# A change to a kernel

A Trainium2 kernel in raw Bass. Each change is traced through the code before it is run; then its result is given, and at the end why.

## The inputs

From the reference program:

~~~python
D_MODEL = 1024
BATCH = 1
SEQ = 512
DEPTH = 1
GRID_W = 64
CTX_LEN = 256
D_CONV = 512
CONV_W = 3
D_RWKV = 512
HEAD_SIZE = 64
N_RWKV_HEADS = D_RWKV // HEAD_SIZE
D_MIX = D_CONV + D_RWKV
D_DECAY_LORA = 64
D_AAA_LORA = 64
D_GATE_LORA = 128
COL_SIZES = (D_CONV, D_CONV, D_CONV, D_RWKV, D_RWKV, D_RWKV, D_GATE_LORA, D_DECAY_LORA, D_DECAY_LORA, D_AAA_LORA, D_AAA_LORA)
COL_SPLITS = (512, 1024, 1536, 2048, 2560, 3072, 3200, 3264, 3328, 3392)
D_IN_PROJ = 3 * D_CONV + 3 * D_RWKV + D_GATE_LORA + 2 * D_DECAY_LORA + 2 * D_AAA_LORA
N_KEYS = 128
N_EXPERTS = N_KEYS * N_KEYS
PEER_HEADS = 8
PEER_TOPK = 16
D_QUERY = 256
D_HALF = D_QUERY // 2
PEER_CHUNK = 128
NORM_EPS = 1e-6
LNX_EPS = 64e-5
kernel_name = 'hybrid_conv_rwkv7_peer_dit_layer'
_drawn_inputs = setup_inputs
def setup_inputs(seed: int = 0) -> dict:
    key = jax.random.key(seed)
    ks = jax.random.split(key, 25)
    L, D = DEPTH, D_MODEL
    def nrm(k, shape, s):
        return jax.random.normal(k, shape, jnp.float32) * s
    return {
        'x': nrm(ks[0], (BATCH, SEQ, D), 1.0),
        'c': nrm(ks[1], (BATCH, D), 1.0),
        'ctx': nrm(ks[2], (BATCH, CTX_LEN, D), 1.0),
        'c_ctx': nrm(ks[3], (D,), 1.0),
        'w_mod': nrm(ks[4], (L, D, 6 * D), 0.5 * D ** -0.5),
        'b_mod': nrm(ks[5], (L, 6 * D), 0.01),
        'norm_gains': 1.0 + nrm(ks[6], (L, 4, D), 0.05),
        'w_in': nrm(ks[7], (L, D, D_IN_PROJ), D ** -0.5),
        'w_out': nrm(ks[8], (L, D_MIX, D), D_MIX ** -0.5),
        'conv_w': nrm(ks[9], (L, CONV_W, D_CONV), CONV_W ** -0.5),
        'tshift_mu': jax.random.uniform(ks[10], (L, 2, 3, D_RWKV), jnp.float32, 0.0, 0.5),
        'decay_w0': jax.random.uniform(ks[11], (L, 2, D_RWKV), jnp.float32, -6.0, 0.0),
        'decay_w2': nrm(ks[12], (L, 2, D_DECAY_LORA, D_RWKV), 0.5 * D_DECAY_LORA ** -0.5),
        'iclr_a0': nrm(ks[13], (L, 2, D_RWKV), 0.5),
        'iclr_a2': nrm(ks[14], (L, 2, D_AAA_LORA, D_RWKV), 0.5 * D_AAA_LORA ** -0.5),
        'gate_w2': nrm(ks[15], (L, D_GATE_LORA, D_RWKV), D_GATE_LORA ** -0.5),
        'k_k': 0.85 + nrm(ks[16], (L, D_RWKV), 0.05),
        'k_a': 1.0 + nrm(ks[17], (L, D_RWKV), 0.05),
        'r_k': nrm(ks[18], (L, N_RWKV_HEADS, HEAD_SIZE), 0.1),
        'lnx_g': 1.0 + nrm(ks[19], (L, D_RWKV), 0.05),
        'lnx_b': nrm(ks[20], (L, D_RWKV), 0.01),
        'peer_wq': nrm(ks[21], (L, D, PEER_HEADS * D_QUERY), D ** -0.5),
        'peer_subkeys': nrm(ks[22], (L, PEER_HEADS, 2, N_KEYS, D_HALF), D_HALF ** -0.5),
        'peer_u': nrm(ks[23], (L, N_EXPERTS, D), D ** -0.5),
        'peer_v': nrm(ks[24], (L, N_EXPERTS, D), D ** -0.5),
    }
def setup_inputs(seed=0):
    import zlib
    import numpy as np
    out = dict(_drawn_inputs(seed))
    spreads = {}
    factors = {'lnx_b': 5.396}
    for name, (base, spread) in spreads.items():
        noise = np.random.default_rng([zlib.crc32(name.encode()), seed]).standard_normal(out[name].shape)
        drawn = base * np.exp(spread * noise) if base else spread * noise
        out[name] = __import__('jax').numpy.asarray(drawn.astype(out[name].dtype))
    for name, factor in factors.items():
        out[name] = (out[name] * factor).astype(out[name].dtype)
    return out
~~~

## The kernel

This version passes the check below. Parts that the changes do not touch are left out, as marked.

~~~python
import concourse.bass as bass
from concourse import mybir
from contextlib import ExitStack
F32 = mybir.dt.float32
U32 = mybir.dt.uint32
ALU = mybir.AluOpType
ACT = mybir.ActivationFunctionType
AX = mybir.AxisListType
P = 128
D = 1024
KT = D // P
T = 512
TC = 256
TT = T + TC
NT = T // P
NTC = TC // P
GRID = 64
DH = 64
PAIRS = 4
# ... lines 20 to 23 left out
MOD_SLABS = [(0, 256), (256, 512), (768, 512), (1280, 512), (1792, 256)]
# ... lines 25 to 29 left out
TOPK = 16
# ... lines 31 to 33 left out
NCAND = sum(m * w for _, m, w in ROWS)
(MP_R, MP_K, MP_V, MN_R, MN_K, MN_V, W0_F, W0_B, A0_F, A0_B, K_K, K_A, R_K, LNX_G, LNX_B,
 CV0, CV1, CV2) = range(18)
NPAR = 18
# ... lines 38 to 50 left out
def _layer(nc, stack, x, c, ctx_in, c_ctx, w_mod, b_mod, norm_gains, w_in, w_out, conv_w, tshift_mu,
# ... lines 52 to 56 left out
    psum_all = stack.enter_context(nc.psum_tensor("banks", [P, 8 * 512], F32))
    psum = [psum_all[:, 512 * i:512 * i + 512] for i in range(8)]
    class Cut:
        def __init__(self, at, end=ARENA):
            self.at, self.end = at, end
        def __call__(self, *shape):
# ... lines 63 to 70 left out
            elif len(shape) == 3:
                a = a.rearrange("p (a b c) -> p a b c", b=shape[1], c=shape[2])
            elif len(shape) == 4:
# ... lines 74 to 78 left out
    ident = keep(P)
    xn = keep(NT, D)
    head_ones = keep(P)
    mix_diag = keep(P)
    par = keep(PAIRS + 1, NPAR)
# ... lines 84 to 95 left out
    ctxn = cut(NTC, D)
    wm = [cut(KT, w) for _, w in MOD_SLABS[:-1]]
    modrow = cut(2 * D)
    prow = cut(P)
    prow2 = cut(P)
    xs = cut(NTC + NT, D)
    pcolA = cut(P)
# ... lines 103 to 112 left out
    wm.append(cut(KT, MOD_SLABS[-1][1]))
# ... lines 114 to 159 left out
    QQ = [cut(2, NB * P) for _ in range(2)]
# ... lines 161 to 164 left out
    LE0, LO0, SV0 = (cut(2, NB * P) for _ in range(3))
    IK0 = cut(2, NB, P)
    LE1, LO1, SV1 = (cut(2, NB * P) for _ in range(3))
# ... lines 168 to 172 left out
    LE2, LO2, SV2 = (cut(2, NB * P) for _ in range(3))
# ... lines 174 to 270 left out
    latents_loaded = [sem(f"latents_loaded{i}") for i in range(NT)]
    context_loaded = [sem(f"context_loaded{i}") for i in range(NTC)]
    wmod_loaded = [sem(f"wmod_loaded{i}") for i in range(len(MOD_SLABS))]
    constants_made = sem("constants_made")
    silu_made = sem("silu_made")
    part_pick_made = sem("part_pick_made")
    params_transposed = sem("params_transposed")
    param_columns_made = sem("param_columns_made")
    mod_products = sem("mod_products")
    mod_rows_moved = sem("mod_rows_moved")
# ... lines 281 to 284 left out
    normed_rows = sem("normed_rows")
    rows_transposed = sem("rows_transposed")
# ... lines 287 to 377 left out
    expert_weights = sem("expert_weights")
    weight_diagonals = sem("weight_diagonals")
    experts_added = sem("experts_added")
    h2_current = sem("h2_current")
    final_scalar = sem("final_scalar")
    final_vector = sem("final_vector")
    output_stored = sem("output_stored")
    passed = sem("waits_passed")
    block = stack.enter_context(nc.Block())
    x_v = x[0].rearrange("(t p) d -> t p d", p=P)
    ctx_v = ctx_in[0].rearrange("(t p) d -> t p d", p=P)
    wmod_v = w_mod[0].rearrange("(p k) n -> p k n", k=KT)
    win_v = w_in[0].rearrange("(k p) n -> p k n", p=P)
    def credit(engine, semaphore, n):
        engine.sem_inc(semaphore, n)
    def apart(engine):
        engine.sem_inc(passed, 1)
    W1, W2 = [psum[0], psum[2]], [psum[1], psum[3]]
    C1, C2 = psum[4], psum[5]
    B = [psum[6], psum[7]]
    ORDER = [[0, 1, 2], [0, 2, 1]]
    ITEMS = [[0, 1, 2, 3], [3, 2, 1, 0]]
    FP = {"g": 1, "nT": 2, "bkT": 3, "vT": 4}
    FS = {"m": 1, "bk": 2, "v": 3}
    FV = {"ge": 1, "go": 2}
    BP = {"a0": 1, "z0": 2, "a1": 3, "t0": 4, "x1": 5, "q": 6}
    BS = {"x0": 1, "q": 2}
    BV = {"a0": 1, "z0": 2, "a1": 3, "x1": 4}
    NFP, NFS, NFV, NBP, NBS, NBV = (len(t) for t in (FP, FS, FV, BP, BS, BV))
    SUB_STEPS = 2 * (SUB - 2) + 2
    NBLK = 3 * PAIRS
    def bcast(m, rows, cols):
        w = cols.stop - cols.start
        return m[rows, cols].unsqueeze(1).broadcast_to([rows.stop - rows.start, NB, w])
# ... lines 412 to 418 stand in the diff
            do(m, m + 2 if m + 2 < NBLK else None, m - 1 if m else None)
        tail()
    def head_step(g, k):
        return 6 * g + k + (1 if g >= 3 else 0)
    def head_rows(g):
        if g < 3:
            return ysum[:, g], ysum[:, 3]
        x = [slice(0, 2), slice(2, NXC)][g - 3]
        return ysum[:, 3, x], head_squares[:, x]
    def head_stats(g, i):
        n = [NXC, NXC, NXC, 2, NXC - 2][g]
        return gn_stats[:, 16 * g + 8 * i:16 * g + 8 * i + n]
    def spread_stats(g, i):
        a = head_stats(g, i)
        return a.unsqueeze(2).broadcast_to([P, a.shape[1], DH])
    def sum_heads(dve, g):
        y, _ = head_rows(g)
        nc.vector.tensor_reduce(head_stats(g, 0), y, AX.X, ALU.add).then_inc(head_norm_vector, 1)
        dve.wait_ge(head_norm_vector, head_step(g, 1))
        nc.vector.tensor_scalar(head_stats(g, 0), head_stats(g, 0), 1.0 / DH, None, ALU.mult).then_inc(head_norm_vector, 1)
    def center_heads(dve, g):
        y, _ = head_rows(g)
        dve.wait_ge(head_norm_vector, head_step(g, 2))
        nc.vector.tensor_tensor(y, y, spread_stats(g, 0), ALU.subtract).then_inc(head_norm_vector, 1)
    def square_heads(act, g):
        y, squares = head_rows(g)
        act.wait_ge(head_norm_vector, head_step(g, 3))
        nc.scalar.activation(squares, y, ACT.Square).then_inc(head_norm_scalar, 1)
    def sum_squares(dve, g):
        _, squares = head_rows(g)
        dve.wait_ge(head_norm_scalar, 2 * g + 1)
        nc.vector.tensor_reduce(head_stats(g, 1), squares, AX.X, ALU.add).then_inc(head_norm_vector, 1)
    def root_heads(act, g):
        act.wait_ge(head_norm_vector, head_step(g, 4))
        nc.scalar.activation(head_stats(g, 1), head_stats(g, 1), ACT.Sqrt, bias=eps[:, 2:3], scale=1.0 / DH).then_inc(head_norm_scalar, 1)
    def scale_heads(dve, g):
        y, _ = head_rows(g)
# ... lines 456 to 478 left out
    def sync4(sp, conv_load):
# ... lines 480 to 532 left out
        def do(m, nxt, chain):
# ... lines 534 to 548 left out
            if m == NBLK - 2:
                for d in range(2):
                    sp.wait_ge(front_products[d], NFP * NBLK)
                for t in range(NT):
# ... lines 553 to 630 left out
    def pool4(pool):
# ... lines 632 to 635 left out
        def identities(k):
            for rows in (LOW, HIGH):
                placed[0] += 1
                nc.gpsimd.tensor_copy(IK[k][rows, :, :, rows], ident[rows, rows].unsqueeze(1).unsqueeze(1).broadcast_to(
                    [DH, 2, NB, DH])).then_inc(identities_placed, 1)
                pool.wait_ge(identities_placed, placed[0])
        S = slice(0, 8 * 2 * NB)
# ... lines 643 to 703 left out
    def scalar4(act, conv_copy):
        def copies(mm, i, which):
# ... lines 706 to 715 left out
            elif (cb, i) == (2, 3):
# ... lines 717 to 813 left out
    def vector4(dve, conv_rows):
# ... lines 815 to 879 left out
        def do(m, nxt, chain):
# ... lines 881 to 912 left out
            elif 0 < p < PAIRS - 1 and b == 2:
# ... lines 914 to 930 left out
    def tensor4(pe, conv_product):
# ... lines 932 to 979 left out
        def turn_pair(p, nxt):
            pe.wait_ge(head_norm_vector, head_step(p, 6))
            pe.wait_ge(front_scalar[0], NFS * NBLK if nxt is None else NFS * nxt + FS["bk"])
            for t in range(4):
                m = nc.tensor.transpose(W2[0][:, P * t:P * t + P], two_chunks(p, t), ident)
# ... lines 985 to 995 left out
        def head_turns(bank, left, s):
            four(lambda i: by_head(lambda rows: bank[rows, DH * i:DH * i + DH], lambda rows: left[rows, i],
                                   lambda rows: ident[rows, rows]), s)
# ... lines 999 to 1012 left out
        def turn_inputs(m, d):
            four(lambda i: nc.tensor.transpose(W2[d][:, P * i:P * i + P], BKs[m % 2][:, d, i], ident), front_products[d])
            pe.wait_ge(values_loaded[d], 16 * m + 16)
            pe.wait_ge(front_scalar[d], NFS * m + FS["m"])
            four(lambda i: nc.tensor.transpose(W1[d][:, P * i:P * i + P], VSs[:, d, i], ident), front_products[d])
# ... lines 1018 to 1113 left out
    def sync5(sp):
# ... lines 1115 to 1140 left out
        sp.wait_ge(mixer_output, NT)
# ... lines 1142 to 1186 left out
    def square_rows(act, t):
        act.wait_ge(norm1_vector, 4 * t + 3)
        nc.scalar.activation(norm_row(t), xn[:, t, :], ACT.Square, accum_out=stats5[:, 4 * t + 2:4 * t + 3]).then_inc(norm1_scalar, 1)
        act.wait_ge(norm1_scalar, 4 * t + 3)
        nc.scalar.activation(stats5[:, 4 * t + 3:4 * t + 4], stats5[:, 4 * t + 2:4 * t + 3], ACT.Sqrt, bias=eps[:, 0:1],
                             scale=1.0 / D).then_inc(norm1_scalar, 1)
# ... lines 1193 to 1229 left out
    def scalar5(act):
# ... lines 1231 to 1249 left out
        square_rows(act, 0)
# ... lines 1251 to 1257 left out
        move_tiles(PAIRS - 1, slice(1, NT), psum[1][:, 0:3 * P]).then_inc(y_moved, 1)
# ... lines 1259 to 1297 left out
    def turn_rows(pe, t):
        for h in range(2):
            if t == 0:
                pe.wait_ge(h2_rows, 2 * h + 2)
            for k in range(4):
                m = nc.tensor.transpose(psum[h][:, P * k:P * k + P], norm_row(t)[:, P * (4 * h + k):P * (4 * h + k) + P], ident)
# ... lines 1304 to 1307 left out
    def tensor5(pe):
        def subkeys(b):
            if b == 2:
                pe.wait_ge(subkeys_moved, 1)
            elif b == 3:
                pe.wait_ge(y_moved, 2 * PAIRS)
            for i in range(4):
                m = nc.tensor.transpose(psum[SUBKEY_BANKS[b]][:, P * i:P * i + P], skn[:, 4 * b + i], ident)
            m.then_inc(subkeys_transposed, 1)
        def queries(h):
# ... lines 1318 to 1321 left out
            elif h == 1:
                pe.wait_ge(wq_low, 48)
            elif h == 4:
# ... lines 1325 to 1343 left out
        nc.tensor.transpose(psum[4][:, 0:P], two_chunks(PAIRS - 1, 0), ident).then_inc(y_transposed, 1)
# ... lines 1345 to 1362 left out
        for t in range(1, NT):
            m = nc.tensor.transpose(psum[1][:, P * (t - 1):P * t], two_chunks(PAIRS - 1, t), ident)
# ... lines 1365 to 1379 left out
    NSL = TOPK
    FROM_SBUF = 3
    V_LAG = 4
    LAST_HEAD = NT * HEADS - 1
# ... lines 1384 to 1386 left out
    PRODUCTS = NSL * LAST_HEAD + len(MULTIPLIED)
# ... lines 1388 to 1393 left out
    def tiles6(engine, body, tail):
        for t in range(NT):
# ... lines 1396 to 1402 left out
    def sync6(sp):
        for t in range(NT - 1):
            sp.wait_ge(final_vector, 4 * t + 8)
            sp.dma_start(out_v[t], out_tile).then_inc(output_stored, 16)
        for h in range(2):
            sp.wait_ge(final_vector, 4 * (NT - 1) + 7 + 2 * h)
            sp.dma_start(out_v[NT - 1][:, 512 * h:512 * h + 512], out_tile[:, 512 * h:512 * h + 512]).then_inc(output_stored, 16)
        sp.wait_ge(output_stored, 16 * NT + 32)
    def pool6(pool):
        def gather(kind, g, hi, j, first):
            ring, table, sems, used = [(u_ring, peer_u[0], u_rows, dots), (v_ring, peer_v[0], v_rows, experts_added)][kind]
            if not (first and hi == 0 and j < RING):
                pool.wait_ge(used, NSL * g + j + 1 - RING)
# ... lines 1416 to 1418 left out
        def body(t, first):
            for h in range(HEADS):
# ... lines 1421 to 1425 left out
                for j in range(NSL):
                    if first and (h, j) == (0, NSL // 2):
# ... lines 1428 to 1431 left out
                    if first and h == 0:
# ... lines 1433 to 1436 left out
                        if j == NSL - 1:
# ... lines 1438 to 1440 left out
                    elif first and h == 1:
                        if j >= RING + V_LAG:
                            gather(1, 0, 0, j - V_LAG, True)
                    elif j >= V_LAG:
                        gather(1, g - 1, (h - 1) % HEADS, j - V_LAG, False)
                    else:
                        gather(1, g - 2, (h - 2) % HEADS, NSL - V_LAG + j, False)
        def tail():
            for j in range(NSL - V_LAG, NSL):
                gather(1, LAST_HEAD - 1, HEADS - 2, j, False)
            for j in LAST_ROWS:
# ... lines 1452 to 1454 left out
                pool.wait_ge(dots, NSL * LAST_HEAD + j + 1)
                row, landed, _ = last_row(j)
# ... lines 1457 to 1460 left out
    def scalar6(act):
        def diags(g, hp, js):
            for j in js:
                if not (isinstance(g, int) and g == 0 and j < 4):
                    act.wait_ge(experts_added, NSL * g + j - 3)
                nc.scalar.activation(diag[:, j % 4], ident, ACT.Identity, scale=expert_w[:, hp % 2, j:j + 1]).then_inc(weight_diagonals, 1)
        def last_diagonals():
            act.wait_ge(expert_weights, LAST_HEAD + 1)
            for k, j in enumerate(MULTIPLIED):
                act.wait_ge(experts_added, NSL * LAST_HEAD + k - 3)
                nc.scalar.activation(diag[:, k % 4], ident, ACT.Identity,
                                     scale=expert_w[:, LAST_HEAD % 2, j:j + 1]).then_inc(weight_diagonals, 1)
        def finish_last():
            t = NT - 1
            nc.scalar.activation(final_stats[:, 5:6], eps[:, 0:1], ACT.Sqrt)
            act.wait_ge(experts_added, PRODUCTS + 1)
            nc.scalar.activation(tail_squares, psum_all[:, 6 * 512:8 * 512], ACT.Square, accum_out=final_stats[:, 0:1]).then_inc(final_scalar, 1)
            act.wait_ge(final_scalar, 4 * t + 1)
            nc.scalar.activation(final_stats[:, 3:4], final_stats[:, 0:1], ACT.Sqrt, bias=eps[:, 0:1], scale=1.0 / D).then_inc(final_scalar, 1)
        def exps(g):
            act.wait_ge(experts_chosen, g + 1)
            act.wait_ge(probabilities, 2 * g)
            nc.scalar.activation(prob, top[:, g % 2], ACT.Exp, bias=neg_largest[:, g % 2:g % 2 + 1],
                                 accum_out=exp_sum[:, 0:1]).then_inc(probabilities_raised, 1)
        def take_outputs(t):
            act.wait_ge(experts_added, NSL * HEADS * (t + 1))
            act.wait_ge(output_stored, 16 * t + 16)
            nc.scalar.activation(out_tile, psum_all[:, 6 * 512:8 * 512], ACT.Identity).then_inc(final_scalar, 1)
            act.wait_ge(final_scalar, 4 * t + 1)
            act.wait_ge(final_vector, 4 * t + 4)
            for h in range(2):
                i = nc.scalar.activation(square_dump[:, 0:512], out_tile[:, 512 * h:512 * h + 512], ACT.Square,
                                         accum_out=final_stats[:, h:h + 1])
                i.then_inc(final_scalar, 1)
                if h == 0:
                    act.wait_ge(final_scalar, 4 * t + 2)
        def root_of_squares(t):
            act.wait_ge(final_vector, 4 * t + 5)
            nc.scalar.activation(final_stats[:, 3:4], final_stats[:, 2:3], ACT.Sqrt, bias=eps[:, 0:1], scale=1.0 / D).then_inc(final_scalar, 1)
        def late_query(i):
            act.wait_ge(late_queries, i + 1)
            nc.scalar.activation(qB[:, i % 2], LATE_QUERY_BANKS[i % 2][:, 0:3 * P], ACT.Identity).then_inc(late_queries_moved, 1)
        def late_scores(i):
            act.wait_ge(late_scores_done, i + 1)
            nc.scalar.activation(SC[:, 1:NT, i, :], v3(LATE_SCORE_BANKS[i % 2][:, 0:3 * P]), ACT.Identity).then_inc(late_scores_moved, 1)
        def body(t, first):
            for h in range(HEADS):
# ... lines 1508 to 1516 stand in the diff
                    diags(0, 0, range(8, 12))
                    square_outputs(act, 3, 0)
                elif first and h == 2:
                    square_rows(act, 3)
                    move_columns(act, 1)
                    move_columns(act, 2)
                    act.wait_ge(expert_weights, 2)
                    diags(1, 1, range(12))
                    move_columns(act, 3)
                elif late is not None:
                    act.wait_ge(expert_weights, g)
                    diags(g - 1, (h - 1) % HEADS, range(4))
                    late_query(2 * late)
                    diags(g - 1, (h - 1) % HEADS, range(4, 9))
                    if h == 1 and not first:
                        root_of_squares(t - 1)
                    late_scores(2 * late)
                    late_query(2 * late + 1)
                    diags(g - 1, (h - 1) % HEADS, range(9, 12))
                elif h or not first:
                    act.wait_ge(expert_weights, g)
                    diags(g - 1, (h - 1) % HEADS, range(8))
                    if h == 1 and not first:
                        root_of_squares(t - 1)
                    diags(g - 1, (h - 1) % HEADS, range(8, 12))
                if g + 1 < NT * HEADS:
                    exps(g + 1)
                nc.scalar.activation(final_stats[:, 6:7], eps[:, 0:1], ACT.Gelu)
                act.wait_ge(dots, NSL * (g + 1))
                if h == HEADS - 1 and t + 1 < NT:
                    nc.scalar.activation(h2cur, H2N[:, t + 1, :], ACT.Identity).then_inc(h2_current, 1)
                nc.scalar.activation(gelu_dot[:, h % 2], acts[:, h % 2], ACT.Gelu).then_inc(gelus, 1)
                if g and late is None:
                    diags(g - 1, (h - 1) % HEADS, range(12, NSL))
                elif g:
                    diags(g - 1, (h - 1) % HEADS, range(12, 14))
                    late_scores(2 * late + 1)
                    diags(g - 1, (h - 1) % HEADS, range(14, NSL))
# ... lines 1555 to 1560 left out
    def vector6(dve):
# ... lines 1562 to 1672 left out
        def topk_beside(g, j):
# ... lines 1674 to 1676 left out
            if g >= 2 and j < 7 and g + 1 < NT * HEADS:
                TOPK_STEPS[j + 8](g + 1)
            if g >= 1 and j >= 8 and g + 2 < NT * HEADS:
# ... lines 1680 to 1696 left out
            dve.wait_ge(final_vector, 4 * t + 7)
            nc.vector.tensor_tensor(out_tile, out_tile, xn[:, t, :], ALU.add).then_inc(final_vector, 1)
        def weigh(g):
            dve.wait_ge(gelus, g + 1)
            if g >= 2:
                dve.wait_ge(weight_diagonals, NSL * (g - 1))
            nc.vector.tensor_tensor(expert_w[:, g % 2], gelu_dot[:, g % 2], softmax_w[:, g % 2], ALU.mult).then_inc(expert_weights, 1)
        credit(dve, final_vector, 4)
        credit(dve, output_stored, 16)
        dve.wait_ge(rows_finished, 7)
        topk_in_halves()
        dve.wait_ge(y_moved, 2 * PAIRS)
        gate_tiles(dve, PAIRS - 1, slice(P, T), 2 * PAIRS)
        dve.wait_ge(rows_finished, 9)
        def body(t, first):
            for h in range(HEADS):
                g = t * HEADS + h
                if first and h == 0:
                    dve.wait_ge(h2_current, 1)
                if h >= 3 or not first:
                    dve.wait_ge(experts_added, NSL * (g - 2))
                for j in range(NSL):
                    if j == 1 and g:
                        weigh(g - 1)
                    if h == 1 and not first and j in (5, 13, 14, 15):
                        {5: sum_squares, 13: invert_root, 14: scale_outputs, 15: add_rows}[j](t - 1)
                    topk_beside(g, j)
                    if j == 2:
                        sum_inverted(g)
                    if j == 3:
                        softmax(g, h)
                    if h == 0 and not first and j == FROM_SBUF:
                        dve.wait_ge(h2_current, t + 1)
                    h2_row = H2N[:, t, :] if h == 0 and not first and j < FROM_SBUF else h2cur
# ... lines 1731 to 1745 stand in the diff
        def sum_rows():
            weigh(LAST_HEAD)
            dve.wait_ge(expert_weights, LAST_HEAD + 1)
            for k, j in enumerate(SUMMED):
                row, landed, n = last_row(j)
                weight = expert_w[:, LAST_HEAD % 2, j:j + 1]
                dve.wait_ge(landed, n)
                if k:
                    dve.wait_ge(tail_rows_summed, k)
                    i = nc.vector.scalar_tensor_tensor(tail_sum, row, weight, tail_sum, ALU.mult, ALU.add)
                else:
                    i = nc.vector.tensor_scalar(tail_sum, row, weight, None, ALU.mult)
                i.then_inc(tail_rows_summed, 1)
        def finish_last():
            t = NT - 1
            dve.wait_ge(final_scalar, 4 * t + 2)
            nc.vector.reciprocal(final_stats[:, 4:5], final_stats[:, 3:4]).then_inc(final_vector, 1)
            dve.wait_ge(output_stored, 16 * t + 16)
            dve.wait_ge(final_vector, 4 * t + 5)
            for h in range(2):
                cols = slice(512 * h, 512 * h + 512)
                nc.vector.scalar_tensor_tensor(out_tile[:, cols], PO[h][:, :], final_stats[:, 4:5],
                                               g2row[:, cols], ALU.mult, ALU.mult).then_inc(final_vector, 1)
                dve.wait_ge(final_vector, 4 * t + 6 + 2 * h)
                nc.vector.tensor_tensor(out_tile[:, cols], out_tile[:, cols], xn[:, t, cols], ALU.add).then_inc(final_vector, 1)
        def tail():
            sum_rows()
            finish_last()
        tiles6(dve, body, tail)
    def tensor6(pe):
        def experts(g, hp, js):
            for j in js:
                pe.wait_ge(weight_diagonals, NSL * g + j + 1)
                pe.wait_ge(v_rows[j % RING], 32 * g + 16 * (j // RING) + 16)
                for h in range(2):
                    m = nc.tensor.matmul(PO[h][:, :], diag[:, j % 4], v_ring[:, j % RING, 512 * h:512 * h + 512],
                                         start=hp == 0 and j == 0, stop=hp == HEADS - 1 and j == NSL - 1)
# ... lines 1783 to 1790 left out
        def late_query(i):
            pe.wait_ge(wq_loaded[i // 2 % 2], 16 * (i // 4) + 16)
            if i == 0:
                pe.wait_ge(h2_columns, 2 * NT)
            elif i % 2 == 0:
# ... lines 1796 to 1807 left out
        def body(t, first):
            for h in range(HEADS):
# ... lines 1810 to 1815 left out
                elif first and h == 1:
# ... lines 1817 to 1820 left out
                    experts(0, 0, range(8, NSL))
                elif first and h == 2:
# ... lines 1823 to 1826 left out
                    experts(1, 1, range(8, NSL))
                elif late is not None:
# ... lines 1829 to 1836 left out
                    experts(g - 1, (h - 1) % HEADS, range(13, NSL))
                else:
                    experts(g - 1, (h - 1) % HEADS, range(NSL))
        def last_products():
            for k, j in enumerate(MULTIPLIED):
                row, landed, n = last_row(j)
                pe.wait_ge(weight_diagonals, NSL * LAST_HEAD + k + 1)
# ... lines 1844 to 1848 left out
            for h in range(2):
                m = nc.tensor.matmul(PO[h][:, :], ident, tail_sum[:, 512 * h:512 * h + 512], start=False, stop=True)
# ... lines 1851 to 1856 left out
    def _(sp):
        sp.dma_start(cc[:, 0, :], c[0].rearrange("(p k) -> p k", k=KT)).then_inc(cond_loaded, 16)
        sp.dma_start(cc[:, 1, :], c_ctx.rearrange("(p k) -> p k", k=KT)).then_inc(cond_loaded, 16)
        def mod_slab(i):
            at, w = MOD_SLABS[i]
# ... lines 1862 to 1864 left out
        for t in range(NTC):
            sp.dma_start(ctxn[:, t, :], ctx_v[t]).then_inc(context_loaded[t], 16)
        sp.dma_start(prow[0:16, :], b_mod[0, 0:2048].rearrange("(r q) -> r q", q=P)).then_inc(param_rows_loaded, 16)
        sp.dma_start(prow[16:24, :], norm_gains[0, 0].rearrange("(r q) -> r q", q=P)).then_inc(param_rows_loaded, 16)
# ... lines 1869 to 1873 left out
        for n, row in enumerate(par_rows):
            sp.dma_start(prow2[4 * n:4 * n + 4, :], row.rearrange("(r q) -> r q", q=P)).then_inc(param_rows_loaded, 16)
# ... lines 1876 to 1879 left out
        for t in range(2, NT):
# ... lines 1881 to 1932 left out
    def _(pool):
# ... lines 1934 to 1939 left out
        put(nc.gpsimd.memset(ident, 0.0))
# ... lines 1941 to 1946 left out
        put(nc.gpsimd.affine_select(out=ident, in_=ident, compare_op=ALU.not_equal, fill=1.0, base=0,
                                    pattern=[[-1, P]], channel_multiplier=1))
        put(nc.gpsimd.memset(head_ones[0:DH, 0:DH], 1.0))
        put(nc.gpsimd.memset(head_ones[DH:P, DH:P], 1.0))
        assert pool_masks(pool) == n_masks
        pool.wait_ge(hT_latent, KT)
        pool.wait_ge(hT_context, KT)
        n[0] = 0
        for tile in (lora, kraw, vraw, rraw, VSb, KRb):
            put(nc.gpsimd.memset(tile, 0.0), pads_zeroed)
        nc.gpsimd.memset(row_pick, 0.0).then_inc(silu_spread, 1)
        pool.wait_ge(silu_spread, 2)
        for g in range(P // DT):
            nc.gpsimd.memset(row_pick[DT * g:DT * g + 1, :], 1.0).then_inc(silu_spread, 1)
            pool.wait_ge(silu_spread, 3 + g)
        put(nc.gpsimd.memset(scan_keep, 1.0), pads_zeroed)
        put(nc.gpsimd.memset(scan_keep.rearrange("p (n c) -> p n c", c=C)[:, :, 0:1], 0.0), pads_zeroed)
        def spills(p):
            pool.wait_ge(vs_ready, 2 * p + 2)
            apart(pool)
            pool.dma_start(vs_dram[p], VSb.rearrange("p a b -> p (a b)")).then_inc(spilled_done, 16)
            for d in range(2):
                pool.wait_ge(pair_dir_ready, 2 * p + d + 1)
                apart(pool)
                pool.dma_start(bk_dram[2 * p + d], BKb[:, d].rearrange("p a b -> p (a b)")).then_inc(spilled_done, 16)
                pool.dma_start(kr_dram[2 * p + d], KRb[:, d].rearrange("p a b -> p (a b)")).then_inc(spilled_done, 16)
        spills(0)
        with pool.Fori(1, PAIRS) as p:
            spills(p)
        for stage in later_stages["pool"]:
            stage(pool)
    @block.scalar
    def _(act):
        act.wait_ge(cond_loaded, 32)
        nc.scalar.activation(ccs, cc, ACT.Sigmoid).then_inc(silu_made, 1)
        act.wait_ge(constants_made, 6)
        def move_mod_rows(i):
# ... lines 1984 to 1995 stand in the diff
            else:
                act.wait_ge(latents_loaded[i - NTC], 16)
                src = xn[:, i - NTC, :]
            nc.scalar.activation(sq, src, ACT.Square, accum_out=ssq[:, i:i + 1]).then_inc(square_sums, 1)
# ... lines 2000 to 2006 stand in the diff
            act.wait_ge(rows_transposed, [2, 2, 2, 2, 4, 5, 7, 8][k])
            nc.scalar.activation(hT[:, k, TC:TT], psum[LATENT_BANKS[k]][:, 0:T], ACT.Identity, bias=shsc[:, k, 0:1],
                                 scale=tab[:, k, 0:1]).then_inc(hT_latent, 1)
        act.wait_ge(projections_made, 1)
        nc.scalar.activation(lo_w[:, TC:TT], psum[0][:, 0:T], ACT.Tanh)
        nc.scalar.activation(lo_w[:, 0:TC], psum[1][:, 0:TC], ACT.Tanh).then_inc(projections_evacuated, 1)
        act.wait_ge(projections_made, 2)
        nc.scalar.activation(lo_a[:, TC:TT], psum[2][:, 0:T], ACT.Identity)
        nc.scalar.activation(lo_a[:, 0:TC], psum[3][:, 0:TC], ACT.Identity).then_inc(projections_evacuated, 1)
        act.wait_ge(projections_made, 3)
        nc.scalar.activation(lo_g, psum[4][:, 0:T], ACT.Sigmoid).then_inc(projections_evacuated, 1)
        def move_parts(p, e):
            act.wait_ge(modulation_rows, 4 * p + 2 * e + 1)
            nc.scalar.activation(row_parts, psum[7][:, 0:T], ACT.Identity).then_inc(modulation_rows_moved, 1)
        def move_row(s):
            act.wait_ge(modulation_rows, 2 * s + 2)
            nc.scalar.activation(all_rows[:, bass.ds(s * T, T)], psum[7][:, 0:T], ACT.Identity).then_inc(modulation_rows_moved, 1)
        def pair(p, first):
            def aux(d, which):
                act.wait_ge(aux_products, 7 * p + [[1, 2], [4, 6]][d][which])
                if which == 0 and (d or not first):
                    act.wait_ge(decay_sums, 2 * p + d)
                if which == 1 and not first:
                    act.wait_ge(pair_dir_ready, 2 * p - 1 + d)
                dst, col = [decay_sig, aa[:, d]][which], 2 * which + d
                bx, bc = (0, 1) if (d, which) == (1, 0) else (5, 6)
                nc.scalar.activation(dst[:, TC:TT], psum[bx][:, 0:T], ACT.Sigmoid, bias=bias4[:, col:col + 1])
                nc.scalar.activation(dst[:, 0:TC], psum[bc][:, 0:TC], ACT.Sigmoid,
                                     bias=bias4[:, col:col + 1]).then_inc(aux_evacuated, 1)
            def factors(d):
                act.wait_ge(decay_sums, 2 * p + d + 1)
                if d or not first:
                    act.wait_ge(pair_dir_ready, 2 * p + d)
                nc.scalar.activation(e1, cum_before, ACT.Exp, scale=-DECAY)
# ... lines 2041 to 2074 left out
            nc.scalar.activation(VSb[DH:P, :, 0:DH], v_c[DH:P], ACT.Identity).then_inc(vs_ready, 1)
            act.wait_ge(aux_products, 7 * p + 5)
            nc.scalar.activation(gate[:, p, :], psum[2][:, 0:T], ACT.Identity).then_inc(aux_evacuated, 1)
            aux(1, 1)
            factors(1)
        pair(0, True)
        with act.Fori(1, PAIRS) as p:
            pair(p, False)
        act.wait_ge(pair_dir_ready, 2 * PAIRS)
        credit(act, conv_steps, 8)
        def conv_copy(q):
            act.wait_ge(projections_made, 3 * q + 3 * PAIRS + 4)
            act.wait_ge(conv_steps, 4 * q + 4)
            nc.scalar.activation(conv_in[q % 2], psum[CONV_BANKS[q][0]][:, 0:T], ACT.Identity).then_inc(projections_evacuated, 1)
        conv_copy(0)
        move_row(2 * PAIRS - 1)
        conv_copy(1)
        scalar4(act, conv_copy)
        for stage in later_stages["scalar"]:
            stage(act)
    @block.vector
    def _(dve):
        n_dv = [0]
        dve.wait_ge(silu_made, 1)
        dve.wait_ge(silu_spread, 1)
        nc.vector.tensor_tensor(silb[:, :, 0:2].rearrange("p k v -> p v k"), cc, ccs, ALU.mult).then_inc(silu_made, 1)
        dve.wait_ge(constants_made, 8)
        nc.vector.tensor_reduce(part_pick, ident.rearrange("p (g c) -> p c g", c=DT)[:, 0:2, :], mybir.AxisListType.X,
                                ALU.add).then_inc(part_pick_made, 1)
        def normed(t):
            src = ctxn[:, t, :] if t < NTC else xn[:, t - NTC, :]
            dve.wait_ge(roots_made, t + 1)
            nc.vector.reciprocal(rstd[:, t:t + 1], rstd[:, t:t + 1]).then_inc(normed_rows, 1)
            dve.wait_ge(normed_rows, 2 * t + 1)
# ... lines 2109 to 2119 stand in the diff
            normed(t)
        dve.wait_ge(mod_products, len(MOD_SLABS) + 1)
        dve.wait_ge(param_columns_made, 3)
        nc.vector.tensor_tensor(shsc, psum[0][:, 0:32].rearrange("p (a b) -> p a b", b=2),
                                pcolA[:, 0:16].unsqueeze(2).broadcast_to([P, 16, 2]), ALU.add).then_inc(mod_columns_made, 1)
        dve.wait_ge(mod_columns_made, 1)
        nc.vector.tensor_scalar(tab, shsc[:, 8:16], 1.0, None, ALU.add).then_inc(mod_columns_made, 1)
        dve.wait_ge(mod_columns_made, 2)
        nc.vector.tensor_tensor(tab, tab, pcolA[:, 16:24].unsqueeze(2).broadcast_to([P, 8, 2]),
                                ALU.mult).then_inc(mod_columns_made, 1)
        dve.wait_ge(mod_columns_made, 3)
        for k in range(KT):
            dve.wait_ge(rows_transposed, [1, 1, 1, 1, 3, 3, 6, 6][k])
            nc.vector.tensor_scalar(hT[:, k, 0:TC], psum[CONTEXT_BANKS[k // 2]][:, TC * (k % 2):TC * (k % 2) + TC],
                                    tab[:, k, 1:2], shsc[:, k, 1:2], ALU.mult, ALU.add).then_inc(hT_context, 1)
        dve.wait_ge(pads_zeroed, 8)
        nc.vector.tensor_copy(bias4, par[:, 0, W0_F:W0_F + 4]).then_inc(pair_biases, 1)
        def chunks(a):
            return a.rearrange("p (n c) -> p n c", c=C)
        def pair(p, first):
            n_dv[0] = 0
            base = p * PAIR_STEPS
            def link(ins):
                n_dv[0] += 1
                ins.then_inc(vector_steps, 1)
                dve.wait_ge(vector_steps, base + n_dv[0])
            def shift(raw, off, cols, dst, dst0, c0, mp, mn):
                o = dst[:, dst0:dst0 + cols]
                link(nc.vector.tensor_scalar(o, raw[:, off:off + cols], pp[:, c0:c0 + 1], None, ALU.mult))
                link(nc.vector.scalar_tensor_tensor(o, raw[:, off - 1:off - 1 + cols], pp[:, mp:mp + 1], o, ALU.mult, ALU.add))
                return nc.vector.scalar_tensor_tensor(o, raw[:, off + 1:off + 1 + cols], pp[:, mn:mn + 1], o, ALU.mult, ALU.add)
            if not first:
                dve.wait_ge(aux_evacuated, 6 * p)
            nc.vector.tensor_copy(pp[:, 0:NPAR], par[:, p, :]).then_inc(pair_params, 1)
# ... lines 2154 to 2217 left out
        n = pair(0, True)
        assert n == PAIR_STEPS, n
        with dve.Fori(1, PAIRS) as p:
            pair(p, False)
        def rows_of(a):
            return a.rearrange("p (n c) -> p n c", c=GRID)
        def conv_rows(q):
            banks = CONV_BANKS[q]
            nc.vector.tensor_copy(pp[:, 0:NPAR], par[:, q, :]).then_inc(pair_params, 1)
            dve.wait_ge(pair_params, q + 6 * PAIRS + 1)
            dve.wait_ge(projections_evacuated, q + 3 * PAIRS + 4)
            dve.wait_ge(projections_made, 3 * q + 3 * PAIRS + 5)
            nc.vector.tensor_tensor(t2[:, 0:T], conv_in[q % 2], psum[banks[1]][:, 0:T], ALU.mult).then_inc(conv_steps, 1)
            dve.wait_ge(conv_steps, 4 * q + 9)
            nc.vector.tensor_scalar(cs[:, 0:T], t2[:, 0:T], pp[:, CV1:CV1 + 1], None, ALU.mult).then_inc(conv_steps, 1)
            dve.wait_ge(conv_steps, 4 * q + 10)
            z, o = rows_of(t2[:, 0:T]), rows_of(cs[:, 0:T])
            nc.vector.scalar_tensor_tensor(o[:, :, 1:], z[:, :, :-1], pp[:, CV0:CV0 + 1], o[:, :, 1:],
                                           ALU.mult, ALU.add).then_inc(conv_steps, 1)
            dve.wait_ge(conv_steps, 4 * q + 11)
            nc.vector.scalar_tensor_tensor(o[:, :, :-1], z[:, :, 1:], pp[:, CV2:CV2 + 1], o[:, :, :-1],
                                           ALU.mult, ALU.add).then_inc(conv_steps, 1)
            dve.wait_ge(conv_steps, 4 * q + 12)
            dve.wait_ge(projections_made, 3 * q + 3 * PAIRS + 6)
            nc.vector.tensor_tensor(yconv[:, q, :], psum[banks[2]][:, 0:T], cs[:, 0:T], ALU.mult).then_inc(stage3_vector_done, 1)
        for q in range(2):
            conv_rows(q)
        vector4(dve, conv_rows)
        for stage in later_stages["vector"]:
            stage(dve)
    @block.tensor
    def _(pe):
        pe.wait_ge(constants_made, 8)
        pe.wait_ge(silu_made, 2)
# ... lines 2252 to 2257 stand in the diff
                    m = nc.tensor.matmul(MOD_ROWS[i][DT * g:DT * g + DT], silb[:, k, :], wm[i][:, k, :], start=r == 0, stop=r == 1)
            m.then_inc(mod_products, 1)
        def mod_columns(i):
            at, w = MOD_SLABS[i]
            pe.wait_ge(mod_rows_moved, i + 1)
            for j in range(at // P, (at + w) // P):
                m = nc.tensor.matmul(psum[0][:, 2 * j:2 * j + 2], modrow[:, P * j:P * j + P], part_pick, start=True, stop=True)
            return m
        def turn_context(k):
            for t in range(NTC):
                at = TC * (k % 2) + P * t
                m = nc.tensor.transpose(psum[CONTEXT_BANKS[k // 2]][:, at:at + P], xs[:, t, P * k:P * k + P], ident)
# ... lines 2270 to 2299 stand in the diff
            turn_context(k)
            turn_context(k + 1).then_inc(rows_transposed, 1)
            for e in range(2):
                pe.wait_ge(hT_latent, k + e - 3)
                for t in range(NT):
                    m = turn_latent(k + e, t)
                m.then_inc(rows_transposed, 1)
        def project(j, bx, bc, loads):
            pe.wait_ge(win_loaded[j], loads)
            for k in range(KT):
                m = nc.tensor.matmul(psum[bx][:, 0:T], wring[:, j, k, :], hT[:, k, TC:TT], start=k == 0, stop=k == KT - 1)
                if bc is not None:
                    m = nc.tensor.matmul(psum[bc][:, 0:TC], wring[:, j, k, :], hT[:, k, 0:TC], start=k == 0, stop=k == KT - 1)
            m.then_inc(projections_made, 1)
        pe.wait_ge(win_loaded[0], 16)
        for k in range(KT):
            pe.wait_ge(hT_latent, k + 1)
            nc.tensor.matmul(psum[0][:, 0:T], wring[:, 0, k, :], hT[:, k, TC:TT], start=k == 0, stop=k == KT - 1)
            pe.wait_ge(hT_context, k + 1)
            m = nc.tensor.matmul(psum[1][:, 0:TC], wring[:, 0, k, :], hT[:, k, 0:TC], start=k == 0, stop=k == KT - 1)
            if k in (1, 3):
                later_columns(k + 3)
        m.then_inc(projections_made, 1)
        project(1, 2, 3, 16)
        project(2, 4, None, 16)
        def low_rank(d, which, bx=5, bc=6):
            src = [lo_w, lo_a][which]
            nc.tensor.matmul(psum[bx][:, 0:T], lora[:, d, which, :], src[:, TC:TT], start=True, stop=True)
            nc.tensor.matmul(psum[bc][:, 0:TC], lora[:, d, which, :], src[:, 0:TC], start=True, stop=True).then_inc(aux_products, 1)
        def parts_of_row(p, e, first):
            if first:
                pe.wait_ge(silu_spread, 2 + P // DT)
            else:
# ... lines 2333 to 2383 left out
        def conv_product(q, j, half=None):
            if half != 1:
                if j == 0:
                    pe.wait_ge(projections_evacuated, 3 * PAIRS + (3 if q < 2 else 3 + q))
                elif q >= 2 and j == 1:
                    pe.wait_ge(conv_steps, 4 * q + 5)
                elif q >= 2:
# ... lines 2391 to 2432 left out
~~~

## The check

Each version is built for the chip and then run in the instruction-level simulator with its race detector on. The run must end, and the outputs must be finite and agree with the reference within bounds. A version can fail by a data race, a semaphore race, a deadlock, NaN or inf, wrong values, a read of memory that it has not written, or a refusal by the build. The simulator fills memory that was never written with NaN and refuses most reads of bytes that still belong to an earlier tile. The race detector takes semaphore waits and drains, with what follows from them, as order. Queue order serves between TensorE's matmuls and transposes, except in the row-tile case below; on another engine it does not order a compute instruction's write after an earlier compute instruction's read, whatever the distance. It also counts as data races, when nothing orders them, two engines on one PSUM bank and 32-partition quadrant, reads included; two matmuls from different row tiles of one tiling mode into one bank and quadrant; and two Pool instructions in which different Q7 cores both read or both write the same 16 partitions, the cores being counted from each operand's start partition. A wait on an engine's compute instruction covers its earlier compute instructions. Most reads of SBUF or PSUM bytes last written under another tensor's name are refused, padding included.

## Change 1, to the kernel above

~~~diff
--- before.py
+++ after.py
@@ -412,7 +412,7 @@
     MOD_BLOCKS = [[0], [1], [2, 3]]
     CONTEXT_BANKS = [2, 5, 2, 5]
     LATENT_BANKS = [3, 4, 6, 7, 3, 4, 6, 7]
-    MOD_ROWS = [psum[6][:, 0:256], psum[7], psum[6], psum[3], psum[1][:, 0:256]]
+    MOD_ROWS = [psum[1][:, 0:w] for _, w in MOD_SLABS]
     LOW, HIGH, ALL = slice(0, DH), slice(DH, P), slice(0, P)
     def steps4(do, tail):
         for m in range(NBLK):
@@ -1508,9 +1508,9 @@
                 g = t * HEADS + h
                 late = late_head(t, h)
                 if first and h == 1:
-                    square_rows(act, 1)
                     act.wait_ge(expert_weights, 1)
                     diags(0, 0, range(4))
+                    square_rows(act, 1)
                     square_outputs(act, 2, 0)
                     diags(0, 0, range(4, 8))
                     square_rows(act, 2)
@@ -1731,15 +1731,15 @@
                     dve.wait_ge(u_rows[j % RING], 32 * g + 16 * (j // RING) + 16)
                     nc.vector.tensor_tensor_reduce(u_ring[:, j % RING, :], u_ring[:, j % RING, :], h2_row, 1.0, 0.0, ALU.mult, ALU.add,
                                                    acts[:, h % 2, j:j + 1]).then_inc(dots, 1)
-                    if first and (h, j) == (0, NSL - 1):
+                    if first and (h, j) == (1, 1):
                         norm_outputs(dve, 1)
-                    elif first and (h, j) == (1, 1):
+                    elif first and (h, j) == (1, 4):
                         norm_rows(dve, 1)
-                    elif first and (h, j) == (1, 5):
+                    elif first and (h, j) == (1, 8):
                         norm_outputs(dve, 2)
-                    elif first and (h, j) == (1, 11):
+                    elif first and (h, j) == (1, 12):
                         norm_rows(dve, 2)
-                    elif first and (h, j) == (1, NSL - 1):
+                    elif first and (h, j) == (2, 1):
                         norm_outputs(dve, 3)
                     elif first and (h, j) == (2, 5):
                         norm_rows(dve, 3)
@@ -1984,12 +1984,7 @@
             at, w = MOD_SLABS[i]
             act.wait_ge(mod_products, i + 1)
             nc.scalar.activation(modrow[:, at:at + w], MOD_ROWS[i], ACT.Identity).then_inc(mod_rows_moved, 1)
-        for i in range(NTC + NT):
-            if i == NTC:
-                move_mod_rows(0)
-                move_mod_rows(1)
-            elif i == NTC + 2:
-                move_mod_rows(2)
+        def row_root(i):
             if i < NTC:
                 act.wait_ge(context_loaded[i], 16)
                 src = ctxn[:, i, :]
@@ -2000,7 +1995,16 @@
             act.wait_ge(square_sums, i + 1)
             nc.scalar.activation(rstd[:, i:i + 1], ssq[:, i:i + 1], ACT.Sqrt, bias=eps[:, 0:1],
                                  scale=1.0 / D).then_inc(roots_made, 1)
+        move_mod_rows(0)
+        row_root(0)
+        row_root(1)
+        move_mod_rows(1)
+        row_root(2)
+        row_root(3)
+        move_mod_rows(2)
+        row_root(4)
         move_mod_rows(3)
+        row_root(5)
         move_mod_rows(4)
         act.wait_ge(mod_columns_made, 3)
         for k in range(KT):
@@ -2109,11 +2113,10 @@
             nc.vector.tensor_scalar(xs[:, t, :], src, rstd[:, t:t + 1], None, ALU.mult).then_inc(normed_rows, 1)
         for t in range(NTC):
             normed(t)
-        dve.wait_ge(params_transposed, 1)
-        nc.vector.tensor_copy(pcolA[:, 0:24], psum[1][:, 0:24]).then_inc(param_columns_made, 1)
         dve.wait_ge(params_transposed, 2)
+        nc.vector.tensor_copy(pcolA[:, 0:24], psum[0][:, 64:88]).then_inc(param_columns_made, 1)
         nc.vector.tensor_copy(par[:, 0:PAIRS].rearrange("p r i -> p i r"),
-                              psum[7][:, 0:4 * NPAR].rearrange("p (i r) -> p i r", r=PAIRS)).then_inc(param_columns_made, 1)
+                              psum[0][:, 96:96 + 4 * NPAR].rearrange("p (i r) -> p i r", r=PAIRS)).then_inc(param_columns_made, 1)
         dve.wait_ge(constants_made, 10)
         nc.vector.tensor_copy(mix_diag, head_ones).then_inc(param_columns_made, 1)
         for t in range(NTC, NTC + NT):
@@ -2252,6 +2255,8 @@
         def mod_rows(i):
             _, w = MOD_SLABS[i]
             pe.wait_ge(wmod_loaded[i], 16)
+            if i:
+                pe.wait_ge(mod_rows_moved, i)
             for r in range(2):
                 for g in range(P // DT):
                     k = 4 * r + g
@@ -2270,30 +2275,33 @@
             return m
         def turn_latent(k, t):
             return nc.tensor.transpose(psum[LATENT_BANKS[k]][:, P * t:P * t + P], xs[:, NTC + t, P * k:P * k + P], ident)
+        def turn_latents(t):
+            pe.wait_ge(normed_rows, 2 * (NTC + t + 1))
+            for k in range(4):
+                m = turn_latent(k, t)
+            return m
         mod_rows(0)
+        pe.wait_ge(part_pick_made, 1)
+        mod_columns(0)
         mod_rows(1)
-        pe.wait_ge(part_pick_made, 1)
         pe.wait_ge(normed_rows, 2 * NTC)
         for k in range(4):
             m = turn_context(k)
         m.then_inc(rows_transposed, 1)
-        mod_columns(0)
-        mod_rows(2)
         mod_columns(1)
         pe.wait_ge(param_rows_loaded, 16 * 20)
-        nc.tensor.transpose(psum[1][:, 0:24], prow[0:24, :], ident[0:24, 0:24]).then_inc(params_transposed, 1)
-        nc.tensor.transpose(psum[7][:, 0:4 * NPAR], prow2[0:4 * NPAR, :], ident[0:4 * NPAR, 0:4 * NPAR]).then_inc(params_transposed, 1)
+        nc.tensor.transpose(psum[0][:, 64:88], prow[0:24, :], ident[0:24, 0:24]).then_inc(params_transposed, 1)
+        nc.tensor.transpose(psum[0][:, 96:96 + 4 * NPAR], prow2[0:4 * NPAR, :], ident[0:4 * NPAR, 0:4 * NPAR]).then_inc(params_transposed, 1)
+        mod_rows(2)
+        turn_latents(0)
+        turn_latents(1)
+        pe.wait_ge(param_columns_made, 2)
+        mod_columns(2)
         mod_rows(3)
-        mod_columns(2)
-        pe.wait_ge(param_columns_made, 2)
-        pe.wait_ge(mod_rows_moved, 4)
-        for t in range(NT):
-            pe.wait_ge(normed_rows, 2 * (NTC + t + 1))
-            for k in range(4):
-                m = turn_latent(k, t)
-        m.then_inc(rows_transposed, 1)
+        turn_latents(2)
+        mod_columns(3)
+        turn_latents(3).then_inc(rows_transposed, 1)
         mod_rows(4)
-        mod_columns(3)
         mod_columns(4).then_inc(mod_products, 1)
         def later_columns(k):
             pe.wait_ge(hT_context, k - 2)
~~~

### Trace

1. Hunks in order.
- MOD_ROWS: all five row products are now in bank 1, widths 256, 512, 512, 512, 256.
- scalar6: `square_rows(act, 1)` goes behind `diags(0, 0, range(4))`.
- vector6: norm_outputs(1) moves from (0,15) to (1,1), norm_rows(1) to (1,4), norm_outputs(2) to (1,8), norm_rows(2) to (1,12), norm_outputs(3) to (2,1).
- Scalar opening: `row_root` interleaved with `move_mod_rows`.
- Vector opening: parameter columns read from bank 0, columns 64:88 and 96:168, after `params_transposed` 2.
- Tensor opening: a new wait in `mod_rows`, per-tile `turn_latents`, a new order, transposes into bank 0.

2. Shapes of MOD_ROWS. Slab widths sum to 2048, and the widest product is 512 fp32, one whole bank. The Scalar copy has `modrow[:, at:at + w]` against `psum[1][:, 0:w]`, equal widths. The matmul uses rows `DT * g:DT * g + DT` of that AP, as before. These fit.

3. Can product i+1 overwrite bank 1 while Scalar reads product i? `mod_rows(i)` begins with `pe.wait_ge(mod_rows_moved, i)`. Slab 1 waits for 1, slab 2 for 2, slab 4 for 4. `move_mod_rows(i)` waits `mod_products` i+1 and raises `mod_rows_moved` to i+1 when its read completes. So writer and reader alternate. The old occupant of bank 1, the 24-column transpose, is gone. No other printed opening instruction writes bank 1 until the context projection, which waits on `hT_latent` 1, and Scalar issues that after `move_mod_rows(4)` behind `mod_columns_made` 3, which needs `mod_products` 6 and so `mod_rows_moved` 5. Bank 1 is ordered.

4. Do the accumulations survive? Each 32-partition group starts with `start=r == 0` and ends at r==1. The Trainium skill's PSUM page says the first matmul clears bits over bank and written quadrants. Groups g lie in different quadrants, and nothing else enters bank 1 between r=0 and r=1. The sums remain whole.

5. Bank 0 contents: `mod_columns` fills columns 0:32 (2j, j = 0..15), the first transpose 64:88, the second 96:168 (72 columns). They are disjoint. Every matmul there is a single `start=True, stop=True`, and clearing bits leaves data, so finished columns stay readable.

6. Do the transposes of K=24 and K=72 clash with the K=128 column products, now in one bank? The check names different row tiles of one tiling mode. The 24-row transpose starts at row 0 in the smallest mode, and the 72-row one needs the full array. All begin at row 0, and no second row tile of the small mode writes there. Queue order then serves.

7. Does Tensor write bank 0 while Vector copies parameters? Vector waits `params_transposed` 2 and then makes both copies, raising `param_columns_made` to 2. Tensor meanwhile runs `mod_rows(2)` in bank 1 and `turn_latents(0)`, `(1)` in banks 3, 4, 6, 7. Then `pe.wait_ge(param_columns_made, 2)` stands before `mod_columns(2)`. Earlier columns 0 and 1 precede the transposes and are covered by their increment. The removed wait for `params_transposed` 1 is subsumed by 2.

8. Are the latent banks free? MOD_ROWS formerly used 3, 6, 7, and the parameter transpose used 7; none does now. Context turns use 2 and 5. Hence the removed `mod_rows_moved` 4 wait guarded banks that no longer hold rows.

9. Deadlock walk of the opening.
- Tensor: product 1; Scalar move 0; `mod_columns(0)` needs `part_pick_made`, which Vector gives before `normed`.
- Product 2 needs moved 1. `normed_rows` 4 needs roots 1 and 2, which Scalar makes directly after move 0.
- Move 1 follows product 2; `mod_columns(1)` sees moved 2. Transposes run once 20 loads land.
- Product 3 needs moved 2. `turn_latents(0)` needs `normed_rows` 6: root 3, behind move 1. `turn_latents(1)` needs 8: root 4, ahead of move 2. Vector reaches normed(2) after its copies and `constants_made` 10.
- `mod_columns(2)` needs moved 3, from product 3. Product 4 follows.
- `turn_latents(2)` needs 10: root 5, behind move 2. `mod_columns(3)` needs moved 4. `turn_latents(3)` needs 12: root 6, behind move 3 and product 4.
- Product 5, move 4, `mod_columns(4)`, `mod_products` 6.
Every wait has its producer earlier. The sync loads' possible waits are in omitted lines.

10. Counts. `rows_transposed` is 1 after context and 2 after the last latent turn; Scalar's list starts 2, 2, 2, 2 and Vector's 1, 1, 1, 1. The value 2 is only raised on tile 3's last transpose, which covers earlier ones. `mod_products` has a single incrementing engine, and so has `param_columns_made`.

11. Is bank 0's `psum[0][:, 0:32]` safe to read at `mod_products` 6? The increment is on the last column matmul. The next write to bank 0 is the projection behind `hT_latent` 1, behind `mod_columns_made` 3. Ordered.

12. Later stage: does Scalar's early `square_rows(act, 1)` move deadlock? It waits `norm1_vector` 7. Vector at (1,1) first runs `weigh(0)`, needing gelus 1, which Scalar made in head 0; this gives `expert_weights` 1. Scalar then passes its wait, and diags 0..3 have no `experts_added` wait. Vector finishes dot (1,1) and runs norm_outputs(1), so 7 comes. Had Scalar kept the old order this would also finish; no cycle either way.

13. Middle: norm_rows(1) at (1,4) needs square_rows(1), already reachable. norm_outputs(2) at (1,8) needs square_outputs(2), next on Scalar. diags 4..7 wait `experts_added` 1..4, needing diagonals 0..3 only. square_rows(2) waits 11 from (1,8); norm_rows(2) at (1,12) follows. Pool's V gathers in head 1 wait on `experts_added` for products whose first four diagonals are made early. Tensor's lines before `experts(0, 0, range(8, NSL))` are left out.

14. Last: norm_outputs(3) at (2,1) follows `weigh(1)`, needing gelus 2. Scalar makes gelu 2 in head 1 after `dots` 32, ahead of `square_rows(act, 3)` in head 2. square_outputs(3) is also ahead. Then norm_rows(3) at (2,5) is behind square_rows(3). No cycle. The old norm_outputs(3) at (1,15) carried no wait that head 2 lacks.

15. Semaphore sequence: norm1_vector order remains outputs 1, rows 1, outputs 2, rows 2, outputs 3, rows 3; the Scalar order is likewise unchanged. Thresholds retain their meaning.

16. One ordering did vanish: diagonals 0..3, and with them the first expert products into banks 6 and 7, used to come after norm_outputs(1). Could norm_outputs(1) read those banks or the diag bytes? Its body is omitted. The old code already ran norm_outputs(2) and (3) beside products, so those sources were elsewhere, but tile 1's source is not shown. This stays a residual risk.

17. Weighing: no printed line yields a fault. The riskiest new access is Vector's read of bank 0 parameters beside Tensor's column products, closed by `pe.wait_ge(param_columns_made, 2)`. The remaining doubt is step 16, which would be a data race. The forecast is that the version should pass.

Verdict before the run: it passes the check (chance of passing: 80 in 100).

### Result

The version passed the check. It also gave the right result on a Trainium2 chip.

## Why change 1 passed

A near version failed with a data race:

~~~text
PsumBankConflict: PSUM bank conflict (core 0): DVE READ(banks) and the earlier PE WRITE(banks) both use PSUM bank 0, partitions 0-31, and nothing orders them: the earlier instruction is PE instruction #32 and engine DVE is only synchronized with PE instructions through #31.
Prior Instruction I-12908 :  PE Matmult out=[dt.float32@banks_set+96:[[4096, 128], [1, 72]]] in=[dt.float32@arena_set:[[53120, 72], [1, 72]], dt.float32@arena_set+38626:[[53120, 72], [1, 128]]] start_tensor_calc=True stop_tensor_calc=True is_transpose=True tile_size=(128, 128) tile_position=(0, 0)  update:S[params_transposed]++1
[cut]
~~~

From that version to this one:

~~~diff
--- before.py
+++ after.py
@@ -1509,7 +1509,7 @@
                 late = late_head(t, h)
                 if first and h == 1:
-                    square_rows(act, 1)
                     act.wait_ge(expert_weights, 1)
                     diags(0, 0, range(4))
+                    square_rows(act, 1)
                     square_outputs(act, 2, 0)
                     diags(0, 0, range(4, 8))
@@ -2114,7 +2114,6 @@
         for t in range(NTC):
             normed(t)
-        dve.wait_ge(params_transposed, 1)
+        dve.wait_ge(params_transposed, 2)
         nc.vector.tensor_copy(pcolA[:, 0:24], psum[0][:, 64:88]).then_inc(param_columns_made, 1)
-        dve.wait_ge(params_transposed, 2)
         nc.vector.tensor_copy(par[:, 0:PAIRS].rearrange("p r i -> p i r"),
                               psum[0][:, 96:96 + 4 * NPAR].rearrange("p (i r) -> p i r", r=PAIRS)).then_inc(param_columns_made, 1)
~~~

The place most easily broken is bank 0. Both parameter transposes now land there, `psum[0][:, 64:88]` and `psum[0][:, 96:96 + 4 * NPAR]` (columns 96 to 168), and each raises `params_transposed` by 1. Vector now issues `dve.wait_ge(params_transposed, 2)` before its first copy, so both Tensor writes are complete before it reads. On the other side, `pe.wait_ge(param_columns_made, 2)` stands before `mod_columns(2)`, the next Tensor write to bank 0.

The near version let the first copy go at `params_transposed` 1. Its message names the `[1, 72]` transpose at `banks_set+96`, PE instruction #32, with DVE synchronized only through #31. The cut message does not print the reader, but it must be the copy of `psum[0][:, 64:88]`: the other copy comes after the wait for 2, which covers #32. The columns are disjoint, but the bank and the quadrant are the same.

The rule comes from the stated check and the message. The Trainium skill's page "PSUM — Partial Sum Buffer" agrees: a Tensor write and a Vector read on one bank and 32-partition quadrant collide even at disjoint columns.

Before the change the transposes used banks 1 and 7, so a first copy at count 1 met no second write in its bank. The moved `square_rows` also differs between the two versions, but the message does not concern it. The near version on a chip: not run.

The trace in hindsight. Step 7 decided it: "Vector waits `params_transposed` 2 and then makes both copies", with `param_columns_made` 2 closing the later writes. It called the removed wait "subsumed by 2" without saying that count 1 would be too weak in a shared bank, and step 17 names only the later guard. Steps 12 to 16 rest partly on the left-out bodies of `norm_outputs`, `norm_rows` and `square_outputs`; step 14's claim about waits of the old `norm_outputs(3)` is a guess. The result settles step 16's doubt about a race, step 6's about row tiles and step 9's about the sync loads, each for this version.

To carry over. When two PSUM results with separate increments are moved into one bank, check that the first reader on another engine waits for the last write into that bank and quadrant that does not itself wait for that reader, not merely for the columns it reads.
